# A change to a kernel

A Trainium2 kernel in Tile. Each change is traced through the code before it is run; then its result is given, and at the end why.

## The inputs

From the reference program:

~~~python
D_MODEL = 1024
BATCH = 1
SEQ = 1024
DEPTH = 1
GRID_W = 64
D_MIX = D_MODEL
D_CONV = D_MIX // 2
D_ATTN = D_MIX - D_CONV
HEAD_DIM = 64
N_HEADS = D_ATTN // HEAD_DIM
CONV_WIDTH = 31
NA_ROWS = 8
NA_COLS = 16
D_FF = -(-8 * D_MODEL // (3 * 256)) * 256
D_IN = 2 * D_CONV + 3 * D_ATTN
EPS = 1e-6
kernel_name = "hybrid_conformer_conv_neighbourhood_attn_block"
_drawn_inputs = setup_inputs
def setup_inputs(seed: int = 0) -> dict:
    key = jax.random.key(seed)
    ks = jax.random.split(key, 16)
    f32 = jnp.float32
    n = lambda k, shape, s: (jax.random.normal(k, shape, f32) * s).astype(f32)
    return {
        "x": n(ks[0], (BATCH, SEQ, D_MODEL), 1.0),
        "norm1_g": 1.0 + n(ks[1], (DEPTH, D_MODEL), 0.02),
        "w_in": n(ks[2], (DEPTH, D_MODEL, D_IN), D_MODEL ** -0.5),
        "q_norm_g": 1.0 + n(ks[3], (DEPTH, HEAD_DIM), 0.02),
        "k_norm_g": 1.0 + n(ks[4], (DEPTH, HEAD_DIM), 0.02),
        "rpb": n(ks[5], (DEPTH, N_HEADS, 2 * NA_ROWS - 1, 2 * NA_COLS - 1), 0.1),
        "dw_kernel": n(ks[6], (DEPTH, CONV_WIDTH, D_CONV), CONV_WIDTH ** -0.5),
        "dw_bias": n(ks[7], (DEPTH, D_CONV), 0.02),
        "conv_ln_g": 1.0 + n(ks[8], (DEPTH, D_CONV), 0.02),
        "conv_ln_b": n(ks[9], (DEPTH, D_CONV), 0.02),
        "w_out": n(ks[10], (DEPTH, D_MIX, D_MODEL), D_MIX ** -0.5),
        "norm2_g": 1.0 + n(ks[11], (DEPTH, D_MODEL), 0.02),
        "w_gate": n(ks[12], (DEPTH, D_MODEL, D_FF), D_MODEL ** -0.5),
        "w_up": n(ks[13], (DEPTH, D_MODEL, D_FF), D_MODEL ** -0.5),
        "w_down": n(ks[14], (DEPTH, D_FF, D_MODEL), D_FF ** -0.5),
    }
def setup_inputs(seed=0):
    import zlib
    import numpy as np
    out = dict(_drawn_inputs(seed))
    spreads = {}
    factors = {'norm1_g': 5.151,
     'q_norm_g': 8.0,
     'k_norm_g': 8.0,
     'rpb': 5.783,
     'dw_bias': 11.391,
     'conv_ln_g': 19.796,
     'conv_ln_b': 19.197,
     'norm2_g': 4.093}
    for name, (base, spread) in spreads.items():
        noise = np.random.default_rng([zlib.crc32(name.encode()), seed]).standard_normal(out[name].shape)
        drawn = base * np.exp(spread * noise) if base else spread * noise
        out[name] = __import__('jax').numpy.asarray(drawn.astype(out[name].dtype))
    for name, factor in factors.items():
        out[name] = (out[name] * factor).astype(out[name].dtype)
    return out
~~~

## The kernel

This version passes the check below. Parts that the changes do not touch are left out, as marked.

~~~python
import numpy as np
import concourse.bass as bass
import concourse.tile as tile
from concourse import bacc, bass_utils, mybir
F32 = mybir.dt.float32
F32R = mybir.dt.float32r
AF = mybir.ActivationFunctionType
OP = mybir.AluOpType
PSUM = bass.MemoryType.PSUM
P = 128
D = 1024
S = 1024
KB = D // P
DC = 512
NH = 8
HD = 64
CW = 31
FF = 2816
FB = FF // P
EPS = 1e-6
NEG = -1e30
GW = 64
AR = 12
SIDE = (16, 17, 18, 19, 20, 21, 22)
WIN = ((0, 24, 8), (8, 32, 0), (24, 32, 0), (40, 24, 0))
# ... lines 26 to 56 left out
def body(tc, a):
    from contextlib import ExitStack
    with ExitStack() as ctx:
        build(ctx, tc, a)
def build(ctx, tc, a):
    nc = tc.nc
    pe, act, dve, pool = nc.tensor, nc.scalar, nc.vector, nc.gpsimd
    sb = ctx.enter_context(tc.tile_pool(name="sb", bufs=1))
    ps = ctx.enter_context(tc.tile_pool(name="ps", bufs=1, space=PSUM))
    ctx.enter_context(tc.manual_schedule())
    dr = ctx.enter_context(tc.tile_pool(name="dr", bufs=1, space=bass.MemoryType.DRAM))
    def T(tag, shape, bufs, name, dt=F32):
        return sb.tile(shape, dt, tag=tag, bufs=bufs, name=name)
    def G(name, dt=F32):
        return T("G", [P, 1024], 25, name, dt)
    def R(name):
        return T("R", [P, 1024], 3, name)
    def H(name, dt=F32):
        return T("H", [P, 4096], 6, name, dt)
    def ST(name, dt=F32):
        return T("st", [P, 512], 5, name, dt)
    def SM(name, n=8):
        return T("sm", [P, 8], 16, name)[:, :n]
    def mm(name):
        return ps.tile([P, 512], F32, tag="mm", bufs=4, name=name)
    def tp(name):
        return ps.tile([P, 512], F32, tag="tp", bufs=2, name=name)
    def cv(name):
        return ps.tile([P, 1024], F32, tag="cv", bufs=1, name=name)
    def split(hi, lo, src, sub=(pool,)):
        act.copy(hi, src)
        n = src.shape[-1] // len(sub)
        for i, eng in enumerate(sub):
            sl = slice(i * n, (i + 1) * n)
            eng.tensor_tensor(*[w[..., sl] for w in (lo, src, hi.bitcast(F32))], OP.subtract)
    def mac(acc, l, r, start, stop):
        (lh, ll), (rh, rl) = l, r
        pe.matmul(acc, lh, rh, start=start, stop=False, skip_group_check=True)
        pe.matmul(acc, lh, rl, start=False, stop=False, skip_group_check=True)
        pe.matmul(acc, ll, rh, start=False, stop=stop, skip_group_check=True)
    def lr(w):
        return w[:, :512], w[:, 512:]
    woven = []
    def weave():
        if woven:
            woven.pop(0)()
    def unravel():
        while woven:
            weave()
    chunks, raws = [], {}
    pos = [0, 0]
    def want(src, name, dst, sub=(pool,)):
        chunks.append((src, name, dst, sub))
    def issue():
        if pos[0] < len(chunks):
            src, name, _, _ = chunks[pos[0]]
            if pos[0] not in raws:
                raws[pos[0]] = R(name + "r")
            d = raws[pos[0]]
            if len(src.shape) == 3:
                d = d.rearrange("p (k m) -> p k m", k=src.shape[1])
            sl = slice(512 if name == "wk0" else 0, None)
            nc.sync.dma_start(d[:, sl], src[:, sl])
            pos[0] += 1
    def take(n=1, ahead=True):
        for _ in range(n):
            i = pos[1]
            while pos[0] <= i:
                issue()
            _, _, dst, sub = chunks[i]
            hi, lo = dst()
            split(hi, lo, raws.pop(i), sub)
            pos[1] += 1
            if ahead and pos[0] < i + 4:
                issue()
    def take_parts(jobs, n=4, sub=pool):
        i = pos[1]
        hi, lo = chunks[i][2]()
        w = 1024 // n
        def part(o):
            sl = slice(o, o + w)
            split(hi[:, sl], lo[:, sl], raws[i][:, sl], (sub,))
            if o + w == 1024:
                raws.pop(i)
                issue()
        pos[1] += 1
        jobs.extend(lambda o=o: part(o) for o in range(0, 1024, w))
    def g_pair(name, into):
        def dst():
            hl = (G(name + "h", F32R), G(name + "l", F32R))
            into.append(hl)
            return hl
        return dst
# ... lines 150 to 160 left out
    def wo_dst(d, k0):
        def dst():
            if (d, k0 // 4) not in woq:
                woq[d, k0 // 4] = H(f"wo{d}{k0}", F32R)
            q = woq[d, k0 // 4]
            o = k0 % 4 * 1024
            hl = (q[:, o:o + 1024], q[:, o + 1024:o + 2048])
            for j in range(2):
                wo[d, k0 + j] = [w[:, j * 512:(j + 1) * 512] for w in hl]
            return hl
        return dst
# ... lines 172 to 177 left out
    FIRST, SECOND, ALL = slice(0, 256), slice(256, 512), slice(0, 512)
    def load_x(t):
        x_t[t] = G(f"x{t}")
        nc.sync.dma_start(x_t[t], a["x"][t * P:(t + 1) * P, :])
    def load_xt(h, kp, sl):
        if (h, kp) not in xr:
            xr[h, kp] = G(f"xt{h}{kp}").rearrange("p (k s) -> p k s", s=512)
        ks = slice(1, 2) if (h, kp, sl) == (0, 0, FIRST) else slice(0, 2)
        nc.sync.dma_start(xr[h, kp][:, ks, sl], a["xt"][h, kp][:, ks, sl])
# ... lines 187 to 215 left out
    t1 = [dr.tile([NH, 16, 15, ncol], F32, name=f"t1{ty}") for ty, ncol in enumerate((24, 32, 24))]
    tf = {(rh, ty): dr.tile([16, 8, NH, AR * t1[ty].shape[-1]], F32, name=f"tf{rh}{ty}")
          for rh in range(2) for ty in range(3)}
    def rstd_of(ss, scale, name):
        n = ss.shape[-1]
        sd = SM(name + "d", n)
        act.activation(sd, ss, AF.Sqrt, bias=eps, scale=scale)
        r = SM(name + "r", n)
        dve.reciprocal(r, sd)
        return r
    r1 = T("r1", [P, 8], 1, "r1")
    def h_split(h, k, sl):
        src, g = xr[h, k // 2][:, k % 2, sl], g1[:, k:k + 1]
        if (h, sl) == (0, FIRST) and k < 2:
            g = xa[:, 256 + k:257 + k]
            if k == 0:
                src = xa[:, :256]
        hi, lo = [w[:, k, sl] for w in hT[h]]
        act.activation(hi, src, AF.Copy, scale=g)
        dve.scalar_tensor_tensor(lo, src, g, hi.bitcast(F32), OP.mult, OP.subtract)
    def bn_sum(t, ss=None):
        st, mv = T("bn", [P, 2, 6], 2, f"sb{t}"), SM(f"sv{t}", 2)
        ss = SM(f"s1{t}", 1) if ss is None else ss
        for i in range(2):
            dve.bn_stats(st[:, i], x_t[t][:, i * 512:(i + 1) * 512])
        dve.bn_aggr(mv, st)
        dve.scalar_tensor_tensor(ss, mv[:, 0:1], mv[:, 0:1], mv[:, 1:2], OP.mult, OP.add)
        return ss, 1.0
    def sq_sum(t, ss=None):
        ss = SM(f"s1{t}", 1) if ss is None else ss
        act.activation(cv(f"j{t}"), x_t[t], AF.Square, accum_out=ss)
        return ss, 1.0 / D
    def stats1(t):
        root1(t, *(bn_sum if t % 2 else sq_sum)(t))
    def root1(t, ss, scale):
        n = ss.shape[-1]
        sd = SM(f"sd1{t}", n)
        act.activation(sd, ss, AF.Sqrt, bias=eps, scale=scale)
        dve.reciprocal(r1[:, t:t + n], sd)
    rb = []
    def r_rows(h):
        if not rb:
            rb.append(G("rb"))
        pt = tp(f"rb{h}")
        for i in range(4):
            pe.transpose(pt[:, i * P:(i + 1) * P], r1[:, 4 * h + i:4 * h + i + 1].to_broadcast([P, P]), ident)
        dve.tensor_copy(rb[0][:, h * 512:(h + 1) * 512], pt)
    def nat(n, t, bank=mm):
        z = bank(f"z{n}{t}")
        h, o = divmod(t * P, 512)
        for k in range(KB):
            mac(z, [q[:, k, o:o + P] for q in hT[h]],
                [q[:, (k % 2) * 512:(k % 2) * 512 + 512] for q in wn[n][k // 2]], k == 0, k == KB - 1)
            weave()
        return z
    u = []
    def span(t):
        lo, hi = max(0, 15 - t), min(S, S + 15 - t)
        return slice(lo, hi), slice(lo + t - 15, hi + t - 15)
# ... lines 275 to 312 left out
    def side():
        next(sides, None)
    conv = conv_taps()
    def pump(n):
        for _ in range(n):
            if not next(conv, False):
                return
# ... lines 320 to 333 left out
    def head_scale(n, t, z, sd):
        r = SM(f"r{n}{t}")
        dve.reciprocal(r, sd)
        zn = ST(f"zn{n}{t}")
        dve.scalar_tensor_tensor(zn.rearrange("p (h d) -> p h d", d=HD), z.rearrange("p (h d) -> p h d", d=HD),
                                 r1[:, t:t + 1], r[:, :, None].to_broadcast([P, NH, HD]), OP.mult, OP.mult)
        return zn
    def head_T(n, t, zn):
        pt = tp(f"zt{n}{t}")
        for c in range(4):
            pe.transpose(pt[:, c * P:(c + 1) * P], zn[:, c * P:(c + 1) * P], ident)
        if n == 0:
            q5 = qT.rearrange("p c (h b j i) -> p c h b j i", h=2, b=4, j=16)
            p5 = pt.rearrange("p (c i b j) -> p c i b j", c=4, i=2, j=16)
            for i in range(2):
                act.activation(q5[:, :, t // 4, :, :, 2 * (t % 4) + i], p5[:, :, i], AF.Copy, scale=qgs)
        else:
            act.activation(kT[:, :, t * P:(t + 1) * P], pt.rearrange("p (c s) -> p c s", s=P), AF.Copy, scale=kg)
    vd = dr.tile([S, 512], F32, name="vd")
    def value_out(t, z):
        vs = ST(f"vs{t}")
        act.activation(vs, z, AF.Copy, scale=r1[:, t:t + 1])
        nc.scalar.dma_start(vd[t * P:(t + 1) * P, :], vs)
    pend = []
    def step(post=None, n_taps=4):
        todo = pend[:]
        pend.clear()
        if post is not None:
            pend.append(post)
        behind()
        for f in todo:
            f(n_taps)
        if not todo:
            pump(n_taps)
        side()
    def head_post(n, t, z, lag=7):
        def f(n_taps):
            sd = head_sq(n, t, z)
            pump(2 + {(1, 5): 3, (0, 1): 2}.get((n, t), 0))
            zn = head_scale(n, t, z, sd)
            pump(1)
            woven.extend([lambda: None] * lag)
            woven.append(lambda: head_T(n, t, zn))
        return f
    def glu_step(c, h, part, accs, extra=None):
        acc = accs[part] = mm(f"gl{c}{h}{part}")
        w = [q.rearrange("p (k m) -> p k m", m=P) for q in wag[1 - part, c][0]]
# ... lines 381 to 385 left out
        def gate(n_taps):
            sg = accs["sg"] = ST(f"sg{c}{h}")
            row = rb[0][:, h * 512:(h + 1) * 512]
            dve.tensor_tensor(sg, acc, row, OP.mult)
            act.activation(sg, sg, AF.Sigmoid)
            pump(2 if (c, h) == (1, 0) else 1)
            dve.tensor_tensor(sg, sg, row, OP.mult)
            pump(n_taps - 2)
        def val(n_taps):
            if h == 0:
                u.append([G(f"u{c}"), False])
            dve.tensor_tensor(u[c][0][:, h * 512:(h + 1) * 512], acc, accs["sg"], OP.mult)
            u[c][1] = h == 1
            pump(3)
# ... lines 400 to 404 left out
        def fill1(ty):
            n = 15 * t1[ty].shape[-1]
            nc.sync.dma_start(t1[ty].rearrange("h j u b -> (h j) (u b)"), neg[:, :n])
        def fill2(rh, ty):
            n = 3 * AR * t1[ty].shape[-1] if ty != 1 else 2 * AR * 32
            for o in range(0, NH * AR * t1[ty].shape[-1], n):
                w = min(n, NH * AR * t1[ty].shape[-1] - o)
                nc.sync.dma_start(tf[rh, ty].rearrange("j i h c -> (j i) (h c)")[:, o:o + w], neg[:, :w])
        def run(ty, j):
            b0, shift = ((max(j - 8, 0), 15), (j, 7), (min(j, 8), 7))[ty]
            o = b0 - j + shift
            nc.sync.dma_start(t1[ty][:, j, :, b0:b0 + 16], a["rpb"][:, :, o:o + 16])
        def rows_of(rh, ty, i):
            ncol = t1[ty].shape[-1]
            a0 = max(i - 4, 0) if rh == 0 else min(i, 4)
            u0 = a0 - i + (7 if rh == 0 else 3)
            nc.sync.dma_start(tf[rh, ty][:, i, :, a0 * ncol:(a0 + 8) * ncol],
                              t1[ty][:, :, u0:u0 + 8, :].rearrange("h j u b -> j h (u b)"))
# ... lines 423 to 431 left out
    def behind(n=6):
        for _ in range(n):
            if aside_dma:
                aside_dma.pop(0)()
    def project(n, t, post):
        z = nat(n, t)
        step(post(n, t, z))
    zs = [mm(f"z1{t}") for t in range(4)]
    def four(kp, js, ts):
        for j, t in ((j, t) for j in js for t in ts):
            k = 2 * kp + j
            mac(zs[t], [q[:, k, t * P:(t + 1) * P] for q in hT[0]],
                [q[:, j * 512:(j + 1) * 512] for q in wn[1][kp]], k == 0, k == KB - 1)
    def first_two(j):
        for part in range(2):
            for t in range(2):
                hi, lo = [q[:, j, t * P:(t + 1) * P] for q in hT[0]]
                wh, wl = [q[:, j * 512:(j + 1) * 512] for q in wn[1][0]]
                if part == 0:
                    pe.matmul(zs[t], hi, wh, start=j == 0, stop=False, skip_group_check=True)
                    pe.matmul(zs[t], lo, wh, start=False, stop=False, skip_group_check=True)
                else:
                    pe.matmul(zs[t], hi, wl, start=False, stop=False, skip_group_check=True)
# ... lines 455 to 490 left out
    for at_, k in zip((3, 4, 6, 7), range(4)):
# ... lines 492 to 522 left out
    def table(rh, ty):
        n = AR * t1[ty].shape[-1]
        src = tf[rh, ty].rearrange("j i h c -> (j i) (h c)")
        if rh == 0 and ty == 0:
            parts = [(G(f"tab{k}")[:, :n * min(3, NH - 3 * k)], 3 * k) for k in range(3)]
        else:
            parts = [(H(f"tab{rh}{ty}")[:, :NH * n], 0)]
        heads = []
        for w, h0 in parts:
            nc.sync.dma_start(w, src[:, h0 * n:h0 * n + w.shape[-1]])
            heads += [w[:, o:o + n] for o in range(0, w.shape[-1], n)]
        return heads
    vwt, vw = {}, {}
    def load_vw(cb, *gs):
        c0, ncol, _ = WIN[cb]
        if gs[0] % 2 == 0:
            vwt[cb, gs[0] // 2] = G(f"vw{cb}{gs[0]}").rearrange("p (g d) -> p g d", d=512)
        w = vwt[cb, gs[0] // 2]
        for r in range(4):
            nc.sync.dma_start(w[r * ncol:(r + 1) * ncol, gs[0] % 2:gs[-1] % 2 + 1, :],
                              vd.rearrange("(g r c) d -> r c g d", r=4, c=GW)[r, c0:c0 + ncol, gs[0]:gs[-1] + 1, :])
        for g in gs:
            vw[cb, g] = w[:4 * ncol, g % 2, :]
    k4 = kT.rearrange("p c (r w) -> p c r w", w=GW)
    order = [(rh, cb) for cb in (0, 3, 1, 2) for rh in range(2)]
    tab, et, es, pTs, os_, at, sums, pp, mx, cvs = {}, {}, {}, {}, {}, {}, {}, {}, {}, {}
    def score_mm(i):
# ... lines 550 to 555 left out
        for hh in range(2):
            s = (mm(f"s{i}{hh}") if s2 is None else lr(s2)[hh])[:, :AR * ncol]
            pe.matmul(s, qT[hh * HD:(hh + 1) * HD, hp, t * P:(t + 1) * P],
                      k4[hh * HD:(hh + 1) * HD, hp, rh * 4:rh * 4 + AR, c0:c0 + ncol], start=True, stop=True)
            out.append(s)
        return out
    def score_max(i, hh, s):
        s_, hp = divmod(i, 4)
        rh, cb = order[s_]
        if i not in es:
            et[i] = G(f"e{i}").rearrange("p (h n) -> p h n", h=2)
            es[i] = et[i][:, :, :AR * WIN[cb][1]]
            sums[i] = SM(f"rs{i}", 2)
        mx[i, hh] = SM(f"mx{i}{hh}", 1)
        dve.tensor_tensor_reduce(out=es[i][:, hh], in0=s[hh], in1=tab[rh, cb][2 * hp + hh], scale=-1.0,
                                 scalar=3.0e38, op0=OP.add, op1=OP.min, accum_out=mx[i, hh])
    def score_exp(i, hh):
        e = es[i][:, hh]
        act.activation(e, e, AF.Exp, bias=mx.pop((i, hh)), scale=-1.0, accum_out=sums[i][:, hh:hh + 1])
    def both(i, s):
        for hh in range(2):
            score_max(i, hh, s)
            score_exp(i, hh)
    def score_norm(i):
        rs = sums.pop(i)
        dve.reciprocal(rs, rs)
        for hh in range(2):
            pool.tensor_scalar(es[i][:, hh], es[i][:, hh], rs[:, hh:hh + 1], 1.0, op0=OP.mult, op1=OP.mult)
    def flip(i):
        s_, hp = divmod(i, 4)
        m = 4 * WIN[order[s_][1]][1]
        if i % 2 == 0:
            cvs[i] = cv(f"p{i}")
        pp[i] = lr(cvs[i]) if i % 2 == 0 else [mm(f"p{i}{hh}") for hh in range(2)]
        for hh, pt in enumerate(pp[i]):
            for g in range(3):
                pe.transpose(pt[:m, g * P:(g + 1) * P], es[i][:, hh, g * m:(g + 1) * m], ident)
    def flip_out(i, hh=None):
        m = 4 * WIN[order[i // 4][1]][1]
        w = et[i][:m, :, :384]
        pTs[i] = [w[:, h].rearrange("p (n q) -> p n q", q=P) for h in range(2)]
        if hh is None:
            dve.tensor_copy(w, cvs[i].rearrange("p (h n) -> p h n", h=2)[:m, :, :384])
        else:
            act.copy(w[:, hh], pp[i][hh][:m, :384])
    def weigh(i):
        s_, hp = divmod(i, 4)
        rh, cb = order[s_]
        if hp == 0:
            os_[s_] = tp(f"o{s_}").rearrange("p (c q) -> p c q", c=4)
        for g in range(3):
            for hh in range(2):
                c = (2 * hp + hh) * HD
                pe.matmul(os_[s_][hh * HD:(hh + 1) * HD, hp], vw[cb, rh + g][:, c:c + HD], pTs[i][hh][:, g],
                          start=g == 0, stop=g == 2)
    def evac_hi(s_):
        rh, cb = order[s_]
        if rh == 0:
            at[cb] = [G(f"at{cb}{w}", F32R).rearrange("p (c t q) -> p c t q", c=4, t=2) for w in range(2)]
        act.copy(at[cb][0][:, :, rh], os_[s_])
    def evac_lo(s_, cs=slice(0, 4)):
        rh, cb = order[s_]
        hi, lo = [w[:, cs, rh] for w in at[cb]]
        dve.tensor_tensor(lo, os_[s_][:, cs], hi.bitcast(F32), OP.subtract)
    def value(t):
        z = nat(2, t, mm if t < 6 else tp)
        step(lambda n_taps: (value_out(t, z), pump(n_taps)))
    jobs = []
    def load_window(cb):
        load_vw(cb, 0, 1)
        load_vw(cb, 2, 3)
# ... lines 627 to 648 left out
    def second():
        both(2, score_mm(2))
        score_norm(2)
# ... lines 652 to 658 left out
    xd = dr.tile([S, D], F32, name="xd")
    cm, x2, xn = [], {}, {}
    def lhs(k, t):
        if k < 4:
            return [w[:, k, t * P:(t + 1) * P] for w in cm]
        return [w[:, k - 4, t // 4, :] for w in at[t % 4]]
    def proj(t, d, acc, ks):
        for k in ks:
            mac(acc, lhs(k, t), wo[d, k], k == 4, k == 3)
            weave()
    def conv_T(t):
        y = cv(f"y{t}")[:, :512] if t in (0, 3) else tp(f"y{t}")
        for c in range(4):
            pe.transpose(y[:, c * P:(c + 1) * P], u[c][0][:, t * P:(t + 1) * P], ident)
        return y
    cs = {}
    def conv_stats(t, y):
        st6, mv, sd = SM(f"bs{t}", 6), SM(f"bm{t}", 2), SM(f"bd{t}", 1)
        dve.bn_stats(st6, y)
        dve.bn_aggr(mv, st6)
        act.activation(sd, mv[:, 1:2], AF.Sqrt, bias=eps)
        cs[t] = y, mv, sd
        if 1 <= t <= 4:
            conv_scale(t - 1)
        if t >= 4:
            conv_scale(t)
# ... lines 685 to 697 left out
    def conv_silu(h, c):
        y = tp(f"z{h}{c}")
        for i in range(4):
            pe.transpose(y[:, i * P:(i + 1) * P], xh[4 * h + i][:, c * P:(c + 1) * P], ident)
        act.activation(y, y, AF.Silu, bias=lnb[:, c:c + 1], scale=lng[:, c:c + 1])
        hi, lo = [w[:, c, h * 512:(h + 1) * 512].rearrange("p (b j i) -> p b j i", b=4, j=16) for w in cm]
        split(hi, lo, y.rearrange("p (i b j) -> p b j i", b=4, j=16), (dve,))
    def rows(ap, t):
        rh, cb = divmod(t, 4)
        return ap.rearrange("(h i w) d -> h w i d", h=2, w=GW)[rh, cb * 16:cb * 16 + 16, :, :]
    def load_x2(t):
        x2[t] = G(f"x2{t}")
        nc.sync.dma_start(x2[t], rows(a["x"], t))
    def resid(t, d, acc):
        dve.tensor_tensor(x2[t][:, d * 512:(d + 1) * 512], acc, x2[t][:, d * 512:(d + 1) * 512], OP.add)
    acc0, xh = [], []
    def attn_half(t):
        acc0.append(mm(f"pj{t}"))
        proj(t, 0, acc0[t], range(4, 8))
    def fill(*ks):
        if not acc0:
            act.activation(warm, eps, AF.Sqrt)
            acc0.append(mm("pj0"))
        proj(0, 0, acc0[0], ks)
# ... lines 722 to 782 left out
    attn_half(3)
    cc = cv("pj45")
    acc0 += [cc[:, :512], cc[:, 512:]]
    proj(4, 0, acc0[4], range(4, 8))
# ... lines 787 to 798 left out
                    weave()
        for t in ts:
            resid(t, 0, acc0[t])
    for t in range(6, 8):
        load_x2(t)
        acc0.append(mm(f"pj{t}"))
        proj(t, 0, acc0[t], (4, 5, 6, 7, 0, 1, 2, 3))
        take(2)
        resid(t, 0, acc0[t])
    sd2 = {}
    def norm2(t):
        nc.sync.dma_start(xd[t * P:(t + 1) * P, :], x2[t])
        ss = SM(f"s2{t}", 1)
        act.activation(cv(f"jk{t}"), x2[t], AF.Square, accum_out=ss)
        sd2[t] = SM(f"r2{t}d", 1)
        act.activation(sd2[t], ss, AF.Sqrt, bias=eps, scale=1.0 / D)
    def norm2_out(t):
        r = SM(f"r2{t}r", 1)
        dve.reciprocal(r, sd2[t])
        xn[t] = G(f"xn{t}")
        dve.scalar_tensor_tensor(xn[t], x2[t], r, g2b, OP.mult, OP.mult)
    HK, QF, I0 = KB // 2, FB // 2, 6
    raw_gu, top, tsum = {}, {}, {}
    def load_gu(i, j):
        if i < FB:
            raw_gu[i, j] = R(f"gu{i}{j}")
            nc.sync.dma_start(raw_gu[i, j], a["gu"][ms[i], j])
    def t_sums(i, ns):
        (b11, b21), (b12, b22) = lr(raw_gu[i, 0]), lr(raw_gu[i, 1])
        for n in ns:
            if n in (1, 3):
                tsum[i, n // 2] = G(f"ts{i}{n}")
            o = lr(tsum[i, (n - 1) // 2])[(n - 1) % 2]
            l, r = ((b12, b11), (b22, lr(tsum[i, 0])[0]), (b22, b12), (b21, lr(tsum[i, 0])[1]))[n - 1]
            dve.tensor_tensor(o, l, r, OP.subtract)
    ORDER = ("m1", "m6", "m2", "m5", "m7", "m3", "m4")
    ms = [m + h * QF for m in range(QF) for h in range(2)]
    products = [(i, p) for p in ("m1", "m2", "m6", "m5", "m7", "m4", "m3") for i in range(2)]
    PARTS = {"m1": {-7: ("P1", "P6"), -5: ("P2", "P5", "P7"), -3: ("P3", "P4")}, "m2": {-1: ("P1", "P6"), 0: ("P2", "P5", "P7"), 2: ("P3", "P4")}}
    products += [(i, p) for i in range(2, FB) for p in ORDER if i < I0 or p not in PARTS]
    starts = {i: products.index((i, "m6")) for i in range(I0, FB, 2)}
    parts_at = {n0 + o: (m, i, g) for i, n0 in starts.items() for m, at_ in PARTS.items() for o, g in at_.items()}
    LEAD = {"load": 3, "P1": 1, "P6": 1, "P7": 1, "P4": 1}
    tasks = [(n, ip) for n, ip in enumerate(products)]
    for n, (m, i, g) in parts_at.items():
        tasks += [(n - LEAD[q] - 0.5, (m, i, q)) for q in (("load",) if "P1" in g else ()) + g if q in LEAD]
    tasks.sort(key=lambda w: w[0])
    quad, raw4, sum4 = {}, {}, {}
    def prep_part(m, i, p):
        j, o = (m, i), 512 * (m == "m2")
        if p == "load":
            raw4[j] = G(f"qr{i}{m}")
            for b in range(2):
                nc.sync.dma_start(raw4[j][:, b * 512:(b + 1) * 512], a["gu"][ms[i + b], 0][:, o:o + 512])
            return
        w = raw4[j]
        w11, w12, w21, w22 = [w[:, o:o + 256] for o in range(0, 1024, 256)]
        if p == "P1":
            quad[j, 0] = lr(G(f"qa{i}{m}", F32R))
            split(*quad[j, 0], w[:, :512], (pool,))
        elif p == "P6":
            sum4[j] = G(f"qs{i}{m}")
            s1, s2, s3, s4 = [sum4[j][:, o:o + 256] for o in range(0, 1024, 256)]
            for o, l, r, op in ((s1, w21, w22, OP.add), (s2, s1, w11, OP.subtract),
                                (s3, w11, w21, OP.subtract), (s4, w12, s2, OP.subtract)):
                dve.tensor_tensor(o, l, r, op)
            quad[j, 1] = lr(G(f"qb{i}{m}", F32R))
            split(*quad[j, 1], sum4[j][:, :512], (pool,))
        elif p == "P7":
            quad[j, 2] = lr(G(f"qc{i}{m}", F32R))
            split(*quad[j, 2], sum4[j][:, 512:], (pool,))
        else:
# ... lines 871 to 873 left out
    tok_raw, tok4, tmp4, pair_sl = {}, {}, {}, [None]
    def quarter_of(m, q):
        k, c = divmod(q, 2)
        k = 2 * k + HK * (m == "m2")
        return [w[:, k:k + 2, c * 256:c * 256 + 256] for w in h2]
    def tok_full(m, q):
        if (m, q // 2) not in tok_raw:
            tok_raw[m, q // 2] = G(f"qt{m}{q // 2}").rearrange("p (c k s) -> p c k s", c=2, s=256)
        hi, lo = quarter_of(m, q)
        pool.tensor_tensor(tok_raw[m, q // 2][:, q % 2], hi.bitcast(F32), lo.bitcast(F32), OP.add)
    def tok_sum(m, n):
        x11, x12, x21, x22 = [tok_raw[m, g][:, c] for g in range(2) for c in range(2)]
        o, l, r = {1: (x11, x12, x11), 3: (x12, x22, x12), 2: (x22, x22, x11), 4: (x21, x21, x22)}[n]
        dve.tensor_tensor(o, l, r, OP.subtract)
    def tok_split(m, n):
        g, c = {1: (0, 0), 2: (1, 1), 3: (0, 1), 4: (1, 0)}[n]
        if n == 4:
            tok4[m, n] = quarter_of(m, 1)
        else:
            t = G(f"qT{n}{m}", F32R).rearrange("p (w k s) -> p w k s", w=2, s=256)
            tok4[m, n] = [t[:, 0], t[:, 1]]
        split(*tok4[m, n], tok_raw[m, g][:, c], (pool,))
    TOK = {12: (tok_full, "m1", 0), 13: (tok_full, "m1", 1), 15: (tok_full, "m1", 3), 17: (tok_full, "m1", 2),
           18: (tok_sum, "m1", 1), 19: (tok_sum, "m1", 3), 20: (tok_sum, "m1", 2), 21: (tok_sum, "m1", 4),
           22: (tok_split, "m1", 2), 24: (tok_split, "m1", 1), 25: (tok_split, "m1", 3), 36: (tok_split, "m1", 4),
           26: (tok_full, "m2", 0), 27: (tok_full, "m2", 1), 28: (tok_full, "m2", 3), 29: (tok_full, "m2", 2),
           30: (tok_sum, "m2", 1), 31: (tok_sum, "m2", 3), 32: (tok_sum, "m2", 2), 33: (tok_sum, "m2", 4),
           34: (tok_split, "m2", 2), 37: (tok_split, "m2", 1), 39: (tok_split, "m2", 3), 40: (tok_split, "m2", 4)}
    def part(m, i, p):
        j = (m, i)
        if p == "P1":
            tmp4[j] = ST(f"qu{i}{m}"), {}
        t, banks = tmp4[j]
        w = {"P1": 0, "P2": 0, "P6": 1, "P5": 1, "P3": 1}.get(p, 2)
        if p in ("P1", "P6", "P7"):
            banks[w] = (tp if w == 2 else mm)(f"q{i}{w}{m}")
        acc = banks[w][:, :256]
        q, h = {"P1": (0, 0), "P2": (0, 1), "P5": (1, 0), "P6": (1, 1), "P7": (2, 0), "P3": (2, 1), "P4": (3, 0)}[p]
        l = [w[:, h * 256:h * 256 + 256] for w in quad[j, q]]
        n = {"P5": 1, "P6": 2, "P7": 3, "P4": 4}.get(p)
        r = tok4[m, n] if n else quarter_of(m, {"P1": 0, "P2": 2, "P3": 3}[p])
        for k in range(2):
            mac(acc, [w[:, k * P:(k + 1) * P] for w in l], [w[:, k] for w in r],
                k == 0 and p in ("P1", "P6", "P7"), k == 1)
        c1, u = t[:, :256], t[:, 256:]
        if p == "P2":
            if m == "m1":
                gt[i], gt[i + 1] = G(f"g{i}"), G(f"g{i + 1}")
            else:
                sl[i], sl[i + 1] = lr(cv(f"sl{i}"))
        to = gt if m == "m1" else sl
        o = {"P2": lambda: to[i][:, :256], "P3": lambda: to[i][:, 256:512], "P4": lambda: to[i + 1][:, :256],
             "P5": lambda: to[i + 1][:, 256:512], "P7": lambda: to[i + 1][:, 256:512], "P1": lambda: c1,
             "P6": lambda: u}[p]()
        r = gt[i + 1][:, 768:] if m == "m2" else o
        if p in ("P1", "P2"):
            act.copy(o, acc)
        else:
            dve.tensor_tensor(r if p == "P5" else o, acc, {"P4": u, "P7": r}.get(p, c1), OP.add)
        if m == "m2" and p in ("P3", "P4"):
            b = i + (p == "P4")
            dve.tensor_tensor(sl[b], sl[b], gt[b][:, :512], OP.add)
            act.activation(sl[b], sl[b], AF.Silu)
    def prep(n=1, upto=None):
        while tasks and (n > 0 if upto is None else tasks[0][0] <= upto):
            n -= 1
            job = tasks.pop(0)[1]
            if len(job) == 3:
                prep_part(*job)
                continue
            i, p = job
            if i < 2:
                if i == 1 and p in ("m6", "m5"):
                    t_sums(i, (1, 2) if p == "m6" else (3, 4))
            elif p == ("m1" if i < I0 else "m6"):
                t_sums(i, (1, 2))
            elif p == ("m6" if i < I0 else "m5"):
                t_sums(i, (3, 4))
            b = {"m1": (0, 0), "m2": (0, 1), "m3": (1, 1)}.get(p)
            m = {"m5": 0, "m6": 1, "m7": 2, "m4": 3}.get(p)
            src = lr(raw_gu[i, b[0]])[b[1]] if b else lr(tsum[i, m // 2])[m % 2]
            top[i, p] = lr(G(f"t{i}{p}", F32R))
            split(*top[i, p], src, (dve,) if i < 2 and p in ("m1", "m2", "m6", "m5") else (pool,))
            if (i, p) == (0, "m2"):
                load_gu(1, 1)
            if (i, p) == (1, "m5"):
                load_gu(2, 0)
            if (i, p) == (0, "m3"):
                load_gu(2, 1)
            if (i, p) == (1, "m3"):
                load_gu(3, 0)
            if i > 1 and p == ("m2" if i < I0 else "m5"):
                load_gu(i + 1, 1)
            if i > 1 and p == "m3":
                load_gu(i + 2, 0)
    h2 = []
    sn, sop = {}, {}
    def s_sum(t, ns, eng):
        (x11, x12), (x21, x22) = lr(xn[t]), lr(xn[t + 4])
        for n in ns:
            if n == 1:
                sn[t] = G(f"sn{t}")
            s1, s2 = lr(sn[t])
            o, l, r, op = ((s1, x21, x22, OP.add), (s2, s1, x11, OP.subtract),
                           (x21, x11, x21, OP.subtract), (x12, x12, s2, OP.subtract))[n - 1]
            eng.tensor_tensor(o, l, r, op)
    def s_rows(n, t):
        return {"S1": lambda: sn[t][:, :512], "S2": lambda: sn[t][:, 512:], "S3": lambda: xn[t + 4][:, :512],
                "S4": lambda: xn[t][:, 512:], "A22": lambda: xn[t + 4][:, 512:]}[n]()
    def s_T(n, kb):
        if kb == 0:
            if n == "S4":
                q = [lr(G(f"S4{i}", F32R)) for i in range(HK)]
                sop[n] = [[w[h] for w in q] for h in range(2)]
            else:
                q = H(n, F32R).rearrange("p (w k s) -> p w k s", w=2, s=512)
                sop[n] = [[q[:, h, i] for i in range(HK)] for h in range(2)]
                sop[n, "all"] = [q[:, h] for h in range(2)]
        two = kb == 2 and n != "S2"
        pt = cv("sp") if two or (n, kb) == ("S2", 2) else tp("sq")
        for j in range(1 + two):
            for t in range(4):
# ... lines 996 to 999 left out
        else:
            for j in range(1 + two):
                split(sop[n][0][kb + j], sop[n][1][kb + j], lr(pt)[j] if kb == 2 else pt, (dve,))
    def s_weave(n):
        skip = lambda: None
        parts = [lambda kb=kb: s_T(n, kb) for kb in range(4 if n == "S2" else 3)]
        woven.extend([skip, skip, skip, skip, parts[0], parts[1], prep, lambda: (parts[2](), parts[3]())] if n == "S2" else
                     [parts[0], skip, parts[1], skip, parts[2]])
# ... lines 1008 to 1013 left out
    for t in (2, 3):
        beside[t][5] = [lambda t=t: t_sums(0, (2 * t - 3, 2 * t - 2))]
    for kb, (t, at_) in enumerate(((4, 7), (5, 1), (5, 3), (5, 7), (6, 1), (6, 3), (6, 7), (7, 1))):
        beside[t].setdefault(at_, []).append(lambda kb=kb: t2_one(kb))
    for t in range(3):
        beside[t + 5].setdefault(6, []).append(lambda t=t: s_sum(t, (1, 2), dve))
    def t2_one(kb):
        pt = tp(f"t20{kb}")
        for i in range(4):
            pe.transpose(pt[:, i * P:(i + 1) * P], xn[i][:, kb * P:(kb + 1) * P], ident)
        split(h2[0][:, kb, :512], h2[1][:, kb, :512], pt, (dve,))
    for t in range(8):
        for n in range(KB):
            woven.append(lambda fs=beside.get(t, {}).get(n, ()): [f() for f in fs])
        acc = mm(f"pk{t}")
        proj(t, 1, acc, (4, 5, 6, 7, 0, 1, 2, 3))
        unravel()
        resid(t, 1, acc)
        norm2(t)
        if t in (3, 4, 5, 6):
            prep()
    sop["A11"], sop["A12"] = ([[w[:, o + k] for k in range(HK)] for w in h2] for o in (0, HK))
    sd = dr.tile([QF, P, 7 * 512], F32, name="sd")
    LEFT = {"m1": "A11", "m2": "A12", "m3": "S4", "m4": "A22", "m5": "S1", "m6": "S2", "m7": "S3"}
    gt, bank, sl, u2, late = {}, {}, {}, {}, []
    def product(i, p):
        w = {"m1": "A", "m2": "A", "m7": "D", "m4": "D"}.get(p, "B")
        if p in ("m1", "m6", "m7"):
            bank[i, w] = (tp if w == "D" and i > 1 else mm)(f"{w}{i}")
        acc, (th, tl), s = bank[i, w], top.pop((i, p)), sop[LEFT[p]]
        for k in range(HK):
            mac(acc, [q[:, k * P:(k + 1) * P] for q in (th, tl)], [s[h][k] for h in range(2)],
                k == 0 and p in ("m1", "m6", "m7"), k == HK - 1)
            weave()
        return acc
    def evac(i, p, acc):
        if p == "m1":
            gt[i] = G(f"g{i}")
        l, r = lr(gt[i])
        if p == "m1":
            (act.copy if i else dve.tensor_copy)(l, acc)
        elif p == "m6":
            u2[i] = ST(f"u2{i}")
            dve.tensor_tensor(u2[i], acc, l, OP.add)
        elif p == "m2":
            sl[i] = ST(f"sl{i}") if i < 2 else acc
            act.activation(sl[i], acc, AF.Silu)
        elif p == "m5":
            dve.tensor_tensor(r, acc, l, OP.add)
        elif p == "m7":
            dve.tensor_tensor(r, acc, r, OP.add)
        elif p == "m3":
            dve.tensor_tensor(l, acc, l, OP.add)
            dve.tensor_tensor(l, sl[i], l, OP.mult)
            keep(i, 0, l)
        else:
            dve.tensor_tensor(acc, acc, u2[i], OP.add)
            act.activation(acc, acc, AF.Silu)
            def f():
                dve.tensor_tensor(r, acc, r, OP.mult)
                keep(i, 1, r)
            late.append(f)
    kept = {}
    def keep(i, j, w):
        k, h = divmod(i, 2)
        kept[h, j] = w
        if (j, h) != (1, 0):
            c = {(0, 0): 4, (0, 1): 5, (1, 1): 6}[j, h]
            nc.sync.dma_start(sd[k][:, c * 512:(c + 1) * 512], w)
        seen.add((i, j))
        if all((2 * k + hh, jj) in seen for hh in range(2) for jj in range(2)):
            g11, g21, g12, g22 = kept[0, 0], kept[0, 1], kept[1, 0], kept[1, 1]
            q = [G(f"sd{k}{n}") for n in range(2)]
            (s1, s2), (s3, s4) = lr(q[0]), lr(q[1])
            def f(n):
                o, x, y, op = ((s1, g21, g22, OP.add), (s2, s1, g11, OP.subtract),
                               (s3, g11, g21, OP.subtract), (s4, g12, s2, OP.subtract))[n]
                dve.tensor_tensor(o, x, y, op)
                if n in (1, 3):
                    nc.sync.dma_start(sd[k][:, n // 2 * 1024:n // 2 * 1024 + 1024], q[n // 2])
            extra.extend(lambda n=n: f(n) for n in range(4))
    seen, extra = set(), []
    SEQ = ("m1", "m2", "m6", "m5", "m7", "m3", "m4")
    COL = {"m1": 4, "m2": 5, "m6": 1, "m5": 0, "m7": 2, "m3": 3, "m4": 6}
    items = [(p, k) for p in SEQ for k in range(QF)]
    wd, sraw, blk, t2, ops, om = {}, {}, {}, {}, {}, {}
    def load_wd(k, h):
        if k not in wd:
            wd[k] = G(f"wd{k}")
        nc.sync.dma_start(wd[k][:, h * 512:(h + 1) * 512], a["wd"][k, :, h * 512:(h + 1) * 512])
    def load_item(n):
        if n >= len(items):
            return
        p, k = items[n]
        if n % 2 == 0:
            sraw[n // 2] = R(f"sr{n}")
        w = lr(sraw[n // 2])[n % 2]
        nc.sync.dma_start(w, sd[k][:, COL[p] * 512:(COL[p] + 1) * 512])
        if p == "m1":
            load_wd(k, 0)
        if p == "m2":
            load_wd(k + QF, 0)
            load_wd(k, 1)
        if p == "m6":
            load_wd(k + QF, 1)
    def t2_at(k):
        if 0 not in t2:
            t2[0] = H("t2")
        return (t2[0] if k < 8 else om["m1"])[:, k % 8 * 512:k % 8 * 512 + 512]
    def prep_item(n):
        if n >= len(items):
            return
        p, k = items[n]
        load_item(n + 4)
        if n % 2 == 0:
            blk[n // 2] = H(f"op{n}", F32R).rearrange("p (n w s) -> p n w s", n=2, s=512)
        q = blk[n // 2][:, n % 2]
        w1, w2 = wd[k], wd.get(k + QF)
        if p == "m2":
            dve.tensor_tensor(w1[:, :512], w1[:, 512:], w1[:, :512], OP.subtract)
        if p == "m6":
            dve.tensor_tensor(t2_at(k), w2[:, 512:], w1[:, :512], OP.subtract)
        if p == "m7":
            dve.tensor_tensor(w1[:, 512:], w2[:, 512:], w1[:, 512:], OP.subtract)
        if p == "m4":
            dve.tensor_tensor(w2[:, :512], w2[:, :512], t2_at(k), OP.subtract)
        src = {"m1": lambda: w1[:, :512], "m2": lambda: w2[:, :512], "m3": lambda: w2[:, 512:],
               "m4": lambda: w2[:, :512], "m5": lambda: w1[:, :512], "m7": lambda: w1[:, 512:],
               "m6": lambda: t2_at(k)}[p]()
        split(q[:, 0], q[:, 1], lr(sraw[n // 2])[n % 2], (dve,))
        split(q[:, 2], q[:, 3], src, (dve,))
        ops[n] = q
    n_prep = [0]
    def prep_items(n):
        for _ in range(n):
            prep_item(n_prep[0])
            n_prep[0] += 1
    NEXT = {"m2": "S2", "m6": "S1", "m5": "S3", "m7": "A22", "m4": "S4"}
    for n, (i, p) in enumerate(products):
        if i == 0 and p in NEXT:
            s_weave(NEXT[p])
        acc = product(i, p)
        for t in {3: (0, 1, 2, 3), 6: (4,), 7: (5,), 8: (6,), 9: (7,)}.get(n, ()):
            s_sum(t % 4, (3 + t // 4,), pool)
        evac(i, p, acc)
        if n == 0:
            norm2_out(7)
            act.activation(warm, eps, AF.Silu)
            s_sum(3, (1, 2), dve)
        if late and p != "m4":
            late.pop(0)()
        if extra and p in ("m2", "m5", "m7", "m6", "m3")[:4 if i < I0 else 5]:
            extra.pop(0)()
        if n in parts_at:
            m, i0, g = parts_at[n]
            for q in g:
                part(m, i0, q)
        if n < 6:
            prep({3: 2, 5: 3}.get(n, 0))
        else:
            prep(upto=n + 4)
        if n in TOK:
            TOK[n][0](*TOK[n][1:])
        if i == FB - 1 and p == "m5":
            for q in range(4):
                load_item(q)
        if i == FB - 1 and p in ("m7", "m3", "m4"):
            prep_items(1 + (p == "m7"))
    while late:
        late.pop(0)()
    while extra:
        extra.pop(0)()
    GA = [mm(f"A{t}d") for t in range(4)]
    GB = [tp("B0d"), tp("B1d"), *lr(cv("B2d"))]
    res = {}
    def load_res(p, t):
        tok, d = {"m2": (0, 0), "m3": (0, 1), "m4": (1, 0), "m7": (1, 1)}[p]
        res[p, t] = ST(f"res{p}{t}")
        nc.sync.dma_start(res[p, t], xd[(4 * tok + t) * P:(4 * tok + t + 1) * P, d * 512:(d + 1) * 512])
    def store(p, t, w, queue=None, o=0):
        tok, d = {"m2": (0, 0), "m3": (0, 1), "m4": (1, 0), "m7": (1, 1)}[p]
        o += d * 512
        (queue or (nc.scalar if p == "m4" else nc.sync)).dma_start(
            rows(a["out"], 4 * tok + t)[:, :, o:o + w.shape[-1]], w)
    def quarter(w, o, t):
        return w[:, o + t * 512:o + t * 512 + 512]
    def finish(p, t):
        acc = (GA if p in ("m1", "m2", "m7", "m4") else GB)[t]
        if p == "m1":
            if t == 0:
                om["m1"] = H("om1")
            (dve.tensor_copy, act.copy)[t % 2](quarter(om["m1"], 2048, t), acc)
        elif p == "m2":
            dve.tensor_tensor(res[p, t], acc, res[p, t], OP.add)
            store(p, t, res[p, t])
        elif p == "m6":
            if t == 0:
                om["u"] = H("ou")
            dve.tensor_tensor(quarter(om["u"], 0, t), acc, quarter(om["m1"], 2048, t), OP.add)
        elif p == "m5":
            dve.tensor_tensor(quarter(om["u"], 2048, t), acc, quarter(om["m1"], 2048, t), OP.add)
        else:
            w = {"m7": quarter(om["u"], 2048, t), "m3": quarter(om["m1"], 2048, t), "m4": quarter(om["u"], 0, t)}[p]
            dve.tensor_tensor(w, acc, w, OP.add)
            if (p, t) != (SEQ[-1], 3):
                store(p, t, w)
    def add_res(p, t):
        w = {"m7": quarter(om["u"], 2048, t), "m3": quarter(om["m1"], 2048, t), "m4": quarter(om["u"], 0, t)}[p]
        pool.tensor_tensor(w, w, res[p, t], OP.add)
    def down(n, t):
        p, k = items[n]
        acc, q = (GA if p in ("m1", "m2", "m7", "m4") else GB)[t], ops[n]
        mac(acc, [q[:, h, t * P:(t + 1) * P] for h in range(2)], [q[:, 2 + h] for h in range(2)],
            k == 0 and p in ("m1", "m6", "m7"), k == QF - 1)
    for s, p in enumerate(SEQ):
        for k in range(QF - 2):
            n = s * QF + k
            for t in range(4):
                down(n, t)
            prep_items(1)
            if p == "m2" and k < 4:
                load_res(p, k)
            for q, at_, k0 in (("m7", "m7", 0), ("m4", "m7", 4), ("m3", "m3", 0)):
                if p == at_ and 0 <= k - k0 < 4:
                    load_res(q, k - k0)
                if p == at_ and 0 <= k - k0 - 2 < 4:
                    add_res(q, k - k0 - 2)
        for ts in ((0,), (1,), (2,)) if p == SEQ[-1] else ((0,), (1,), (2, 3)):
            for t in ts:
                for k in (QF - 2, QF - 1):
                    down(s * QF + k, t)
            for t in ts:
                finish(p, t)
            if 1 in ts or 3 in ts:
                prep_items(1)
            if p == "m7" and 0 in ts:
                add_res("m4", 3)
            if p == SEQ[-1] and 1 in ts:
                finish(p, 3)
    for half in range(2):
        acc, cols = GB[half][:, :256], slice(half * 256, half * 256 + 256)
        for k in (QF - 2, QF - 1):
            q = ops[(len(SEQ) - 1) * QF + k]
            mac(acc, [q[:, h, 3 * P:] for h in range(2)], [q[:, 2 + h, cols] for h in range(2)], k == QF - 2, k == QF - 1)
        w = quarter(om["u"], 0, 3)[:, cols]
        dve.tensor_tensor(w, acc, w, OP.add)
        store(SEQ[-1], 3, w, (nc.scalar, nc.sync)[half], half * 256)
def kernel(**inputs):
    arrays = layout(inputs)
    nc = bacc.Bacc("TRN2", target_bir_lowering=False, num_devices=1, dynamic_dma_scratch_size=64)
    aps, ins = {}, {}
    for k, v in arrays.items():
        ins[f"in_{k}"] = v
        aps[k] = nc.dram_tensor(f"in_{k}", v.shape, mybir.dt.from_np(v.dtype), kind="ExternalInput").ap()
    aps["out"] = nc.dram_tensor("out_0_dram", (S, D), F32, kind="ExternalOutput").ap()
    with tile.TileContext(nc) as tc:
        body(tc, aps)
    r = bass_utils.run_bass_kernel_spmd(nc, [ins], core_ids=[0])
    return r.results[0]["out_0_dram"][None]
~~~

## The check

Each version is built for the chip and then run in the instruction-level simulator with its race detector on. The run must end, and the outputs must be finite and agree with the reference within bounds. A version can fail by a data race, a semaphore race, a deadlock, NaN or inf, wrong values, a read of memory that it has not written, or a refusal by the build. The simulator fills memory that was never written with NaN and refuses most reads of bytes that still belong to an earlier tile. Tile gives a tile its slot at its first write; tiles of one tag take their slots in the order in which the code first writes them, while other ready work may be reordered; a deadlock over slots is found when the kernel is built.

## Change 1, to the kernel above

~~~diff
--- before.py
+++ after.py
@@ -817,7 +817,7 @@
         dve.reciprocal(r, sd2[t])
         xn[t] = G(f"xn{t}")
         dve.scalar_tensor_tensor(xn[t], x2[t], r, g2b, OP.mult, OP.mult)
-    HK, QF, I0 = KB // 2, FB // 2, 6
+    HK, QF = KB // 2, FB // 2
     raw_gu, top, tsum = {}, {}, {}
     def load_gu(i, j):
         if i < FB:
@@ -835,9 +835,14 @@
     ms = [m + h * QF for m in range(QF) for h in range(2)]
     products = [(i, p) for p in ("m1", "m2", "m6", "m5", "m7", "m4", "m3") for i in range(2)]
     PARTS = {"m1": {-7: ("P1", "P6"), -5: ("P2", "P5", "P7"), -3: ("P3", "P4")}, "m2": {-1: ("P1", "P6"), 0: ("P2", "P5", "P7"), 2: ("P3", "P4")}}
-    products += [(i, p) for i in range(2, FB) for p in ORDER if i < I0 or p not in PARTS]
-    starts = {i: products.index((i, "m6")) for i in range(I0, FB, 2)}
-    parts_at = {n0 + o: (m, i, g) for i, n0 in starts.items() for m, at_ in PARTS.items() for o, g in at_.items()}
+    FIRST_I = {"m1": 6, "m2": 8}
+    parted = lambda i, p: i >= FIRST_I.get(p, FB)
+    products += [(i, p) for i in range(2, FB) for p in ORDER if not parted(i, p)]
+    starts = {i: products.index((i, "m6")) for i in range(2, FB, 2)}
+    parts_at = {n0 + o: (m, i, g) for i, n0 in starts.items() for m, at_ in PARTS.items() if parted(i, m)
+                for o, g in at_.items()}
+    n0 = starts[FB - 2]
+    parts_at.update({n0 + 2: ("m2", FB - 2, ("P3",)), n0 + 5: ("m2", FB - 2, ("P4",))})
     LEAD = {"load": 3, "P1": 1, "P6": 1, "P7": 1, "P4": 1}
     tasks = [(n, ip) for n, ip in enumerate(products)]
     for n, (m, i, g) in parts_at.items():
@@ -893,12 +898,12 @@
             t = G(f"qT{n}{m}", F32R).rearrange("p (w k s) -> p w k s", w=2, s=256)
             tok4[m, n] = [t[:, 0], t[:, 1]]
         split(*tok4[m, n], tok_raw[m, g][:, c], (pool,))
-    TOK = {12: (tok_full, "m1", 0), 13: (tok_full, "m1", 1), 15: (tok_full, "m1", 3), 17: (tok_full, "m1", 2),
-           18: (tok_sum, "m1", 1), 19: (tok_sum, "m1", 3), 20: (tok_sum, "m1", 2), 21: (tok_sum, "m1", 4),
-           22: (tok_split, "m1", 2), 24: (tok_split, "m1", 1), 25: (tok_split, "m1", 3), 36: (tok_split, "m1", 4),
-           26: (tok_full, "m2", 0), 27: (tok_full, "m2", 1), 28: (tok_full, "m2", 3), 29: (tok_full, "m2", 2),
-           30: (tok_sum, "m2", 1), 31: (tok_sum, "m2", 3), 32: (tok_sum, "m2", 2), 33: (tok_sum, "m2", 4),
-           34: (tok_split, "m2", 2), 37: (tok_split, "m2", 1), 39: (tok_split, "m2", 3), 40: (tok_split, "m2", 4)}
+    TOK = {12: (tok_full, "m1", 0), 14: (tok_full, "m1", 1), 16: (tok_full, "m1", 3), 18: (tok_full, "m1", 2),
+           19: (tok_sum, "m1", 1), 20: (tok_sum, "m1", 3), 21: (tok_sum, "m1", 2), 22: (tok_sum, "m1", 4),
+           24: (tok_split, "m1", 2), 27: (tok_split, "m1", 1), 30: (tok_split, "m1", 3), 36: (tok_split, "m1", 4),
+           31: (tok_full, "m2", 0), 33: (tok_full, "m2", 1), 38: (tok_full, "m2", 3), 40: (tok_full, "m2", 2),
+           41: (tok_sum, "m2", 1), 42: (tok_sum, "m2", 3), 43: (tok_sum, "m2", 2), 44: (tok_sum, "m2", 4),
+           46: (tok_split, "m2", 2), 48: (tok_split, "m2", 1), 50: (tok_split, "m2", 3), 51: (tok_split, "m2", 4)}
     def part(m, i, p):
         j = (m, i)
         if p == "P1":
@@ -945,9 +950,9 @@
             if i < 2:
                 if i == 1 and p in ("m6", "m5"):
                     t_sums(i, (1, 2) if p == "m6" else (3, 4))
-            elif p == ("m1" if i < I0 else "m6"):
+            elif p == ("m6" if parted(i, "m1") else "m1"):
                 t_sums(i, (1, 2))
-            elif p == ("m6" if i < I0 else "m5"):
+            elif p == ("m5" if parted(i, "m1") else "m6"):
                 t_sums(i, (3, 4))
             b = {"m1": (0, 0), "m2": (0, 1), "m3": (1, 1)}.get(p)
             m = {"m5": 0, "m6": 1, "m7": 2, "m4": 3}.get(p)
@@ -962,7 +967,7 @@
                 load_gu(2, 1)
             if (i, p) == (1, "m3"):
                 load_gu(3, 0)
-            if i > 1 and p == ("m2" if i < I0 else "m5"):
+            if i > 1 and p == ("m5" if parted(i, "m2") else "m2"):
                 load_gu(i + 1, 1)
             if i > 1 and p == "m3":
                 load_gu(i + 2, 0)
@@ -1038,12 +1043,18 @@
     gt, bank, sl, u2, late = {}, {}, {}, {}, []
     def product(i, p):
         w = {"m1": "A", "m2": "A", "m7": "D", "m4": "D"}.get(p, "B")
-        if p in ("m1", "m6", "m7"):
+        alone = p == "m2" and parted(i, "m1")
+        first = p in ("m1", "m6", "m7") or alone
+        if alone:
+            if i % 2 == 0:
+                pair_sl[0] = lr(cv(f"A{i}"))
+            bank[i, w] = pair_sl[0][i % 2]
+        elif first:
             bank[i, w] = (tp if w == "D" and i > 1 else mm)(f"{w}{i}")
         acc, (th, tl), s = bank[i, w], top.pop((i, p)), sop[LEFT[p]]
         for k in range(HK):
             mac(acc, [q[:, k * P:(k + 1) * P] for q in (th, tl)], [s[h][k] for h in range(2)],
-                k == 0 and p in ("m1", "m6", "m7"), k == HK - 1)
+                k == 0 and first, k == HK - 1)
             weave()
         return acc
     def evac(i, p, acc):
@@ -1057,6 +1068,8 @@
             dve.tensor_tensor(u2[i], acc, l, OP.add)
         elif p == "m2":
             sl[i] = ST(f"sl{i}") if i < 2 else acc
+            if parted(i, "m1"):
+                dve.tensor_tensor(acc, acc, l, OP.add)
             act.activation(sl[i], acc, AF.Silu)
         elif p == "m5":
             dve.tensor_tensor(r, acc, l, OP.add)
@@ -1162,7 +1175,7 @@
             s_sum(3, (1, 2), dve)
         if late and p != "m4":
             late.pop(0)()
-        if extra and p in ("m2", "m5", "m7", "m6", "m3")[:4 if i < I0 else 5]:
+        if extra and p in ("m2", "m5", "m7", "m6", "m3")[:5 if parted(i, "m2") else 4]:
             extra.pop(0)()
         if n in parts_at:
             m, i0, g = parts_at[n]
~~~

### Trace

1. The hunks in order.
 - `I0` goes. `FIRST_I = {"m1": 6, "m2": 8}` and `parted(i, p)` replace it.
 - `products` gains `m2` for i = 6 and 7. `starts` now begins at i = 2, `parts_at` is filtered by `parted`, and the last pair's P3 and P4 are separated.
 - `TOK` keys move; these touch tag "G" tiles and `h2`.
 - In `prep`, `t_sums` goes by `parted(i, "m1")` and the load of `raw_gu[i + 1, 1]` (tag "R", 3 slots) by `parted(i, "m2")`.
 - `product` gives a lone `m2` half of a `cv` tile (two PSUM banks).
 - `evac` adds `l` to that half before Silu.
 - The `extra` pop count goes by `parted(i, "m2")`.

2. Indices. The first 14 products are i = 0, 1, and i = 2..5 take 14..41.
 - i = 6: m6 42, m2 43, m5 44, m7 45, m3 46, m4 47. i = 7: 48..53.
 - i = 8: m6 54, m5 55, m7 56, m3 57, m4 58. Five per block follow; i = 20 starts at 114 and i = 21 at 119, ending at 123.
 - `parts_at` for m1: 35, 37, 39 (i = 6); 47, 49, 51 (i = 8); 57, 59, 61 (i = 10).
 - For m2: 53, 54, 56 (i = 8); 63, 64, 66 (i = 10); last 113, 114, then 116 for P3 and 119 for P4. No key is shared except 116, which is overwritten on purpose.

3. Is P4 at 119 early enough? Its reader is `dve.tensor_tensor(l, sl[i], l, OP.mult)` for (21, m3) at 122. P4 adds `gt[21][:, :512]`, and l of `gt[21]` changes only at 122. P5's scratch `gt[i + 1][:, 768:]` is consumed by P7 at 114, before m5 of 21 at 120. The left operand's task sorts at 117.5, before 119.

4. `TOK` for m1. Splits 2, 1, 3 at 24, 27, 30 precede P6 at 35 and P5/P7 at 37. Split 4 overwrites `quarter_of("m1", 1)` in `h2` at 36. The last product on `A11` is (5, m1) at 35, and P4 reads the new value at 39. The fulls (12, 14, 16, 18) come before the sums (19..22), in the old order 1, 3, 2, 4.

5. `TOK` for m2. Fulls run at 31, 33, 38, 40 and sums at 41..44. Splits are at 46 (P6 at 53), 48 and 50 (P5/P7 at 54), and 51 (P4 at 56). Split 4 overwrites part of `A12` at 51; the last whole m2 product is (7, m2) at 49. In order.

6. The `cv` tile. `pair_sl[0] = lr(cv("A6"))` is first written at 43 and its second half at 49. The last read is (7, m3) at 52. `cv("sl8")` comes with P2 at 54, so the single slot is free. Each half is one 2 KiB bank, and `first` makes k = 0 start the group, so stale written-bits do not matter. The Trainium skill's PSUM page confines `first_mm` to the output's bank, so half 1 leaves half 0 alone.

7. `evac` for m2. `dve.tensor_tensor(acc, acc, l, OP.add)` has one PSUM and one SBUF input and an fp32 output, legal for VectorE. `l` is `gt[6]` or `gt[7]`, written by the m1 parts at 37 and 39. The sum M1 + M2 is what the shared A bank held for i < 6. Values hold.

8. PSUM tags. `mm` has 4 slots: at 35 and 36 A5, B5, q0, q1 make four, as before; later blocks drop A. `tp` has 2: at the end q2 lives 114..119 and D20 116..119, whose late job pops before the part. D21 starts at 121. Enough.

9. Tag "G" (25 slots), at the end of iteration 48, where growth is most likely.
 - S4 4, gt6/gt7 2, tops 4, ts7 1, m1 token tiles 3, m2 token tiles 2, raw m2 tokens 2, m1 quads qa/qb/qc 3, m2 raw4/qs/qa/qb 4: 25.
 - P4's operand is in the left-out part of `prep_part`, so an exact total cannot be formed. The same count for the passing version at iteration 36 gives S4 4, gt 2, tops 4, ts 1, m1 tokens 3, m2 token 1, raw tokens 3, and 7 more: also 25. No excess over the passing peak shows.

10. Tag "R": do `load_gu` and `t_sums` still agree on when a raw tile is finished? Take i = 6. The prep order is m6, m2, m5, m7, m3, m4.
 - Prep (4, m3) loads `raw_gu[6, 0]`, prep (5, m2) loads `raw_gu[6, 1]`, and prep (5, m3) loads `raw_gu[7, 0]`. After the split of (5, m3) nothing reads block 5's raw tiles. Live: [6,0], [6,1], [7,0], all three slots.
 - Prep (6, m6): `parted(6, "m1")` is true, so `t_sums(i, (1, 2))`. It frees nothing.
 - Prep (6, m2), at iteration 39: the split reads `raw_gu[6, 0]`. Then `p == ("m5" if parted(i, "m2") else "m2")`, with `parted(6, "m2")` being 6 >= 8, false, fires `load_gu(7, 1)`, a fourth "R" tile.
 - Prep (6, m5), at iteration 40: `parted(6, "m1")` selects `t_sums(i, (3, 4))`. Its n = 4 takes `b21`, which is `lr(raw_gu[i, 0])[1]`. So `raw_gu[6, 0]` is read after the load that needs its slot. [6,1] is needed until m3, and [7,0] by all of block 7.

11. Did the old code keep these apart? For i = 2 to 5 the sums (3, 4) came at m6, and the load at m2 followed the last read of [i,0]. For i >= 6 both were at m5, with `t_sums` at the top of the iteration and `load_gu` after the split. In each case the fourth tile was requested after the last read. The change leaves i = 6 and 7 with the load at m2 and the sums at m5; i = 7 repeats it with `load_gu(8, 1)` against [7,0].

12. Can reordering rescue it? The load is a sync DMA and the late read a VectorE subtract whose inputs are already loaded, so the data alone forms no cycle. If later work could be placed while the load waits, the slot would come free. But the body runs under `tc.manual_schedule()`, which points to placement in written order. There, the load waits for a release that depends on an instruction behind it. How strict that mode is cannot be read from the printed lines.

13. The `extra` pops: k = 2 jobs enter at 42 and pop at 42, 43, 44, 45 on m6, m2, m5, m7. Enough slots in the sequence for four jobs.

14. Weighing. The arithmetic, operand order, PSUM banks and token tiles hold on paper. The one fault is the fourth "R" tile at (6, m2) with three slots held, one until `t_sums(6, (3, 4))`. The forecast is a slot deadlock found at the build; the doubt left is whether the scheduler may run the later subtract first.

Verdict before the run: it deadlocks (chance of passing: 13 in 100).

### Result

The version deadlocked.

~~~text
DeadlockException: Deadlock detected!
Tile gu71_5008 (needed by I-5009, InstDMACopy from kernel.py::825) is waiting for a slot of tag 'R' of pool 'sb' (bufs=3); all of that tag's slots are held by gu60_4736, gu61_4835, gu70_4912.
If the tiles on a line above must be live at the same time, raise bufs= for their tag or give some of them another tag.
  line 1282, in kernel: with tile.TileContext(nc) as tc:
~~~

## Trying a fix

Step 10 found this fault: `gu71_5008` is its fourth "R" tile, refused while `gu60_4736`, `gu61_4835` and `gu70_4912` hold `bufs=3`. The load must follow the late sums for i = 6 and 7. Separately, "G" needs earlier m2 token splits, since iteration 50 would likely hold 26 tiles.

~~~diff
--- before.py
+++ after.py
@@ -904,5 +904,5 @@
            31: (tok_full, "m2", 0), 33: (tok_full, "m2", 1), 38: (tok_full, "m2", 3), 40: (tok_full, "m2", 2),
            41: (tok_sum, "m2", 1), 42: (tok_sum, "m2", 3), 43: (tok_sum, "m2", 2), 44: (tok_sum, "m2", 4),
-           46: (tok_split, "m2", 2), 48: (tok_split, "m2", 1), 50: (tok_split, "m2", 3), 51: (tok_split, "m2", 4)}
+           45: (tok_split, "m2", 2), 46: (tok_split, "m2", 1), 47: (tok_split, "m2", 3), 49: (tok_split, "m2", 4)}
     def part(m, i, p):
         j = (m, i)
@@ -968,5 +968,5 @@
             if (i, p) == (1, "m3"):
                 load_gu(3, 0)
-            if i > 1 and p == ("m5" if parted(i, "m2") else "m2"):
+            if i > 1 and p == ("m5" if parted(i, "m1") else "m2"):
                 load_gu(i + 1, 1)
             if i > 1 and p == "m3":
~~~

The load now comes after `t_sums(i, (3, 4))` and the m5 split, so `raw_gu[i, 0]` is finished. Splits at 45, 46, 47 and 49 follow the sums, and split 4 still follows `(7, m2)` at 49. They cut the token tiles to six before iteration 50, where "G" then reaches 25 of 25. Peaks at 48 and 49 also reach 25. The remaining risk is the left-out P4 operand, or a transient slot missed in that exact count. Chance of passing: 84 in 100.

The patched version passed the check.

The run confirms that the two hunks together pass; the patched version was not run on a chip. The load hunk cures the slot order, giving up the earlier start of `load_gu(7, 1)` and `load_gu(8, 1)`. The `TOK` hunk moves four of the change's splits. The cause's `"G" needs earlier m2 token splits` is not established: no message named "G", and 26 and 25 rest on a guess at left-out lines of `prep_part`.

## Why change 1 failed

The rule that decides the case: where each engine runs in written order, the first write of a tile beyond its tag's slots must not need a last use that itself waits, through an engine's order, a tag's order or the data, for that first write. It comes from `return T("R", [P, 1024], 3, name)`, `ctx.enter_context(tc.manual_schedule())` and the message.

What protected these lines before was that the load and the sums turned on the same threshold, `I0`. The change made the load follow `parted(i, "m2")` and left the sums on `parted(i, "m1")`, which disagree for i = 6 and 7. The "R" fault needs only these two to agree again; moving the token splits plays no part in it.

On a chip. The build stops while the instructions are being ordered, so no program exists and nothing reaches a chip.

The trace in hindsight. Step 10 decided it, and its tiles and iterations recount correctly from `prep(upto=n + 4)`. Step 12 left open whether the scheduler might run the later subtract first; the message settles that it did not. Step 9's tag "G" total rested on the left-out part of `prep_part`, and it counted only iteration 48 of the changed kernel, while the try's count puts the higher total at iteration 50. The patched version differs in the load condition and in four `TOK` keys, so its pass shows that 25 "G" slots suffice with the moved splits, and that the banks and values of steps 3, 4 and 6 to 8 hold there. It confirms neither the itemised total of 25 nor the split positions of step 5. The trace named no second fault, and the runs showed none.

To carry over. When a change splits one threshold into two, as `I0` into `FIRST_I`, check for every block between them that, under `tc.manual_schedule()`, a load that finds all of its tag's slots held is still written after the last use of the tile it displaces, since each condition may now follow a different threshold.
